# A change to a kernel

A Trainium2 kernel in Tile. Each change is traced through the code before it is run; then its result is given, and at the end why.

## The inputs

From the reference program:

~~~python
D_MODEL = 1024
BATCH = 1
SEQ = 512
DEPTH = 2
RET_HEADS = 4
RET_HEAD_DIM = 128
RET_WIDTH = RET_HEADS * RET_HEAD_DIM
RET_CHUNK = 128
ROPE_BASE = 10000.0
HGRN_HEADS = 4
HGRN_HEAD_DIM = 128
HGRN_WIDTH = HGRN_HEADS * HGRN_HEAD_DIM
HGRN_CHUNK = 32
CONV_WIDTH = 512
CONV_KERNEL = 31
N_BRANCH = 3
D_FF = 2816
FFN_CONV_KERNEL = 3
ALPHA = (2.0 * DEPTH) ** 0.25
BETA = (8.0 * DEPTH) ** -0.25
LN_EPS = 1e-5
IN_SEGMENTS = (RET_WIDTH,) * 4 + (HGRN_WIDTH,) * 4 + (CONV_WIDTH,) * 2 + (N_BRANCH * D_MODEL,)
D_IN = sum(IN_SEGMENTS)
VALUE_SEGMENTS = (2, 6, 8)
kernel_name = "hybrid_retention_hgrn2_conformer_deepnorm"
_first_inputs = setup_inputs
_narrow_inputs = setup_inputs
~~~

The reference program's inputs, by name, type and shape:

~~~text
x: float32 [1, 512, 1024]
c: float32 [1, 1024]
positions: int32 [1, 512]
w_ada: float32 [2, 1024, 6144]
b_ada: float32 [2, 6144]
w_in: float32 [2, 1024, 8192]
ret_norm_g: float32 [2, 512]
hgrn_lb_logits: float32 [2, 512]
hgrn_norm_g: float32 [2, 512]
conv_w: float32 [2, 31, 512]
conv_b: float32 [2, 512]
conv_ln_g: float32 [2, 512]
conv_ln_b: float32 [2, 512]
w_branch: float32 [2, 3, 512, 1024]
w_out: float32 [2, 1024, 1024]
ln1_g: float32 [2, 1024]
ln1_b: float32 [2, 1024]
ffn_w_up: float32 [2, 1024, 5632]
ffn_conv_w: float32 [2, 3, 5632]
ffn_conv_b: float32 [2, 5632]
ffn_w_down: float32 [2, 2816, 1024]
ln2_g: float32 [2, 1024]
ln2_b: float32 [2, 1024]
~~~

## The kernel

This version passes the check below. Lines that stand in the diff are not repeated here, as marked.

~~~python
import math
from contextlib import ExitStack
import numpy as np
import concourse.bass as bass
import concourse.tile as tile
from concourse import mybir
from concourse._compat import with_exitstack
F32 = mybir.dt.float32
F32R = mybir.dt.float32r
I32 = mybir.dt.int32
U8 = mybir.dt.uint8
AF = mybir.ActivationFunctionType
ALU = mybir.AluOpType
L = 2
D = 1024
S = 512
P = 128
KT = D // P
NH = 4
CW = 512
CK = 31
DFF = 2816
# ... lines 23 to 28 stand in the diff
CO, NCOL = {}, 0
for _n, _w in _COLS:
    CO[_n] = NCOL
    NCOL += _w
ADA_FIRST = [((1, j), (0, j)) for j in range(8)]
ADA_REST = ([((2, 2 * i), (2, 2 * i + 1)) for i in range(4)] + [((4, j), (3, j)) for j in range(8)]
            + [((5, 2 * i), (5, 2 * i + 1)) for i in range(4)])
ADA = ADA_FIRST + ADA_REST
def w_plan():
    plan = [("quad", k, [SEG["cb"], SEG["ca"], SEG["cb"] + 128, SEG["ca"] + 128]) for k in range(4)]
    for i in (2, 3):
        plan += [("in", SEG["cb"] + 128 * i), ("in", SEG["ca"] + 128 * i)]
    def tok(seg):
# ... lines 42 to 57 stand in the diff
W_PLAN = w_plan()
NW = len(W_PLAN)
@with_exitstack
def trunk(ctx, tc, xT, cT, pos, ada, wts, cols, lbl, rope_c, decay, hmask, outT):
    nc = tc.nc
    mm = nc.tensor.matmul
    act = nc.scalar.activation
    tt = nc.vector.tensor_tensor
    stt = nc.vector.scalar_tensor_tensor
    ts = nc.vector.tensor_scalar
    ptt = nc.gpsimd.tensor_tensor
    pts = nc.gpsimd.tensor_scalar
    const = ctx.enter_context(tc.tile_pool(name="const", bufs=1))
    wp = ctx.enter_context(tc.tile_pool(name="wp", bufs=1))
    bp = ctx.enter_context(tc.tile_pool(name="bp", bufs=1))
    pp = ctx.enter_context(tc.tile_pool(name="pp", bufs=1, space=bass.MemoryType.PSUM))
    n_ = [0]
# ... lines 75 to 84 stand in the diff
    def po():
        return pp.tile([P, S], F32, tag="po", name=nm("po"), bufs=2)
    def const_tile(shape, name, dt=F32):
        return const.tile(shape, dt, tag=name, name=name)
# ... lines 89 to 97 stand in the diff
    nc.gpsimd.memset(avg_c, 1.0 / 512)
    nc.gpsimd.memset(avg_x, 1.0 / 1024)
    cond = const_tile([P, KT], "cond")
    nc.sync.dma_start(cond, cT)
    act(cond, cond, AF.Silu)
    colt, modt = [], []
    for l in range(L):
        colt.append(const_tile([P, NCOL], f"cols{l}"))
        modt.append(const_tile([P, 48], f"mod{l}"))
    nc.sync.dma_start(colt[0], cols[0])
    def col(l, name, i):
        o = CO[name] + i
# ... lines 110 to 115 stand in the diff
            raw = wp.tile([P, 1024], F32, tag="adaraw", name=nm("ar"), bufs=2)
            nc.sync.dma_start(raw, ada[l, 2 * i + half])
            for k in range(4):
                kt = 4 * half + k
                src = raw[:, 256 * k:256 * (k + 1)]
                if kt == 0:
# ... lines 122 to 127 stand in the diff
        for h in range(2):
            s, j = ADA[i][h]
            o = s * 8 + j
            dst = modt[l][:, o:o + 1]
# ... lines 132 to 149 stand in the diff
            act(hi, src, AF.Copy)
        lo = big(F32R)
        tt(lo, src, hi.bitcast(F32), ALU.subtract)
        return hi, lo
    def mm3(dst, a, b, first, last):
# ... lines 155 to 191 stand in the diff
        stt(y, t, 1.5, y, ALU.add, ALU.mult)
        return y
    ropec = const_tile([P, 2], "ropec")
    nc.sync.dma_start(ropec, rope_c)
    CC = const_tile([P, S], "CC")
    SS = const_tile([P, S], "SS")
    def rope_tables():
        pi = big(I32)
        nc.sync.dma_start(pi, pos.partition_broadcast(P))
        ang, k, t = big(), big(), big()
        nc.vector.tensor_copy(ang, pi)
        ts(ang, ang, ropec[:, 0:1], None, ALU.mult)
# ... lines 204 to 214 stand in the diff
        ts(t, ang, -1.0, None, ALU.mult)
# ... lines 216 to 225 stand in the diff
        tt(l0, l0, mx, ALU.subtract)
        tt(l1, l1, mx, ALU.subtract)
        s0, s1 = lbt[:, 8:12], lbt[:, 12:16]
        tt(lbt[:, 16:20], l0, l1, ALU.subtract)
        act(s0, lbt[:, 16:20], AF.Sigmoid)
        act(s1, lbt[:, 16:20], AF.Sigmoid, scale=-1.0)
# ... lines 232 to 294 stand in the diff
            mm(z[:, sl], ke[:, sl], q[:, sl], start=True, stop=True)
        nc.vector.copy_predicated(pd, msk[:, 7 * 256:NM], z)
# ... lines 297 to 337 stand in the diff
        mm(o[:, 0:128], v[0][:, hs], pd[:, 0:128], start=False, stop=False)
        mm(o[:, 128:256], v[1][:, hs], pd[:, 128:256], start=False, stop=False)
        mm(o[:, 256:384], v[1][:, hs], pf[:, 384:512], start=False, stop=False)
        mm(o[:, 384:512], v[1][:, hs], pg[:, 0:128], start=False, stop=False)
# ... lines 342 to 504 stand in the diff
            for t2 in range(2):
# ... lines 506 to 589 stand in the diff
            out[i] = _ktile(w_in, 4 * p[1], 4, p[2], 256)
        elif p[0] == "br":
            out[i] = _ktile(w_branch[p[1]], 0, 4, 256 * p[2], 256)
        elif p[0] == "out":
            out[i] = _ktile(w_out, 0, 8, 128 * p[1], 128)
        elif p[0] == "up":
            out[i] = _ktile(w_up, 0, 8, 128 * p[1], 128)
        else:
            out[i] = down[p[1]].transpose(1, 0, 2).reshape(128, 1024)
    return out
def _ada_chunks(w):
    out = np.empty((48, 128, 1024), np.float32)
    for i, pair in enumerate(ADA):
        for half in range(2):
            o = out[2 * i + half].reshape(128, 4, 2, 128)
            for h, (s, j) in enumerate(pair):
                o[:, :, h, :] = _ktile(w, 4 * half, 4, 1024 * s + 128 * j, 128).reshape(128, 4, 128)
    return out
def _fcols(a):
    return a.reshape(-1, 128).T
def _shape_constants():
    p = np.arange(128)
    inv = np.float32(10000.0) ** (-np.arange(64, dtype=np.float32) / np.float32(64))
    rope_c = np.stack([inv[p % 64], np.where(p < 64, -1.0, 1.0)], axis=1).astype(np.float32)
    t = np.arange(512)
    rel = t[None, :] - p[:, None]
    decay = np.zeros((NH, 128, 512), np.float32)
    for h in range(NH):
        lg = math.log1p(-2.0 ** (-5.0 - h))
        decay[h] = np.where(rel >= 0, np.exp(lg * np.maximum(rel, 0)) * 128.0 ** -0.5, 0.0)
    hmask = np.zeros((128, 7 * 256 + 512), np.int32)
    for lev in range(7):
        m = 1 << lev
        tok = np.array([x for x in range(512) if (x // m) % 2 == 1]) % 128
        first = (p // m) % 2 == 0
        hmask[:, 256 * lev:256 * (lev + 1)] = (p[:, None] // (2 * m) == tok[None, :] // (2 * m)) & first[:, None]
    hmask[:, 7 * 256:] = p[:, None] == t[None, :] % 128
    return rope_c, decay, hmask
def kernel(**inputs):
    import concourse.bacc as _bacc
    from concourse.bass_utils import run_bass_kernel_spmd as _run
    a = {k: np.asarray(v) for k, v in inputs.items()}
    rope_c, decay, hmask = _shape_constants()
    cols = np.empty((L, 128, NCOL), np.float32)
    for l in range(L):
        parts = (("b_ada", a["b_ada"]), ("retg", a["ret_norm_g"]), ("hgg", a["hgrn_norm_g"]), ("cw", a["conv_w"]),
                 ("cb", a["conv_b"]), ("clg", a["conv_ln_g"]), ("clb", a["conv_ln_b"]), ("ln1g", a["ln1_g"]),
                 ("ln1b", a["ln1_b"]), ("fw", a["ffn_conv_w"]), ("fb", a["ffn_conv_b"]), ("ln2g", a["ln2_g"]),
                 ("ln2b", a["ln2_b"]))
        for name, v in parts:
            c = _fcols(v[l])
            cols[l, :, CO[name]:CO[name] + c.shape[1]] = c
    lg = a["hgrn_lb_logits"]
    arrays = {
        "xT": np.ascontiguousarray(a["x"][0].T.reshape(8, 128, 512)),
        "cT": np.ascontiguousarray(_fcols(a["c"][0])),
        "pos": np.ascontiguousarray(a["positions"][0]),
        "ada": np.stack([_ada_chunks(a["w_ada"][l]) for l in range(L)]),
        "wts": np.stack([_chunks(a["w_in"][l], a["w_branch"][l], a["w_out"][l], a["ffn_w_up"][l],
                                 a["ffn_w_down"][l]) for l in range(L)]),
        "cols": cols,
        "lbl": np.ascontiguousarray(np.concatenate([_fcols(lg[0]), _fcols(lg[1])], axis=1)),
        "rope_c": rope_c,
        "decay": decay,
        "hmask": hmask,
    }
    nc = _bacc.Bacc("TRN2", target_bir_lowering=False, num_devices=1)
    args = [nc.dram_tensor(n, v.shape, mybir.dt.from_np(v.dtype), kind="ExternalInput").ap()
            for n, v in arrays.items()]
    args.append(nc.dram_tensor("outT", (8, 128, 512), F32, kind="ExternalOutput").ap())
    with tile.TileContext(nc) as tc:
        trunk(tc, *args)
    r = _run(nc, [arrays], core_ids=[0])
    out = r.results[0]["outT"]
    return np.ascontiguousarray(out.reshape(1024, 512).T).reshape(1, 512, 1024)
~~~

## The check

Each version is built for the chip and then run in the instruction-level simulator with its race detector on. The run must end, and the outputs must be finite and agree with the reference within bounds. A version can fail by a data race, a semaphore race, a deadlock, NaN or inf, wrong values, a read of memory that it has not written, or a refusal by the build. The simulator fills memory that was never written with NaN and refuses most reads of bytes that still belong to an earlier tile. Tile gives a tile its slot at its first write; tiles of one tag take their slots in the order in which the code first writes them, while other ready work may be reordered; a deadlock over slots is found when the kernel is built.

## Change 1, to the kernel above

~~~diff
--- before.py
+++ after.py
@@ -23,6 +23,9 @@
 FT = DFF // P
 ALPHA = (2.0 * L) ** 0.25
 EPS = 1e-5
+NB = 48
+NHL = 4
+LA = 2
 SEG = {n: 512 * i for i, n in enumerate(("rq", "rk", "rv", "rg", "gq", "gf", "gi", "gg", "ca", "cb", "gates"))}
 _COLS = (("b_ada", 48), ("retg", 4), ("hgg", 4), ("cw", CK * 4), ("cb", 4), ("clg", 4), ("clb", 4),
          ("ln1g", 8), ("ln1b", 8), ("fw", 3 * 44), ("fb", 44), ("ln2g", 8), ("ln2b", 8))
@@ -42,16 +45,17 @@
         return [("tok", c, SEG[seg] + 256 * g) for g in range(2) for c in range(2)]
     plan += tok("gi")
     for i in range(NH):
-        plan += [("in", SEG["gq"] + 128 * i), ("in", SEG["gf"] + 128 * i), ("in", SEG["gg"] + 128 * i)]
+        plan += [("in", SEG["gf"] + 128 * i), ("in", SEG["gq"] + 128 * i), ("in", SEG["gg"] + 128 * i)]
     plan += tok("rv")
     for i in range(NH):
         plan += [("in", SEG["rq"] + 128 * i), ("in", SEG["rk"] + 128 * i), ("in", SEG["rg"] + 128 * i)]
-    for jp in range(4):
-        for b in range(3):
+    for b in (2, 1, 0):
+        for jp in range(4):
             c = SEG["gates"] + D * b + 256 * jp
             plan += [("in", c), ("in", c + 128), ("br", b, jp)]
     plan += [("out", j) for j in range(8)]
-    for j in range(FT):
+    plan += [("upq", k, [0, DFF, 128, DFF + 128]) for k in range(4)]
+    for j in range(2, FT):
         plan += [("up", j), ("up", FT + j)]
     plan += [("down", c) for c in range(FT)]
     return plan
@@ -75,10 +79,11 @@
     def nm(s):
         n_[0] += 1
         return f"{s}{n_[0]}"
-    NB = 48
     def big(dt=F32, w=S):
         return bp.tile([P, w], dt, tag="B", name=nm("b"), bufs=NB)
-    def pm(w=S):
+    def hbuf():
+        return bp.tile([P, S], F32R, tag="H", name=nm("h"), bufs=16)
+    def pm():
         return pp.tile([P, S], F32, tag="pm", name=nm("pm"), bufs=4)
     def ps():
         return pp.tile([P, S], F32, tag="ps", name=nm("ps"), bufs=2)
@@ -89,9 +94,9 @@
     avg_h = const_tile([P, P], "avg_h")
     avg_c = const_tile([P, P], "avg_c")
     avg_x = const_tile([P, P], "avg_x")
-    avg_4 = avg_c
     one_c = const_tile([P, 1], "one_c")
     eps_c = const_tile([P, 1], "eps_c")
+    warm = const_tile([P, 1], "warm")
     nc.vector.memset(one_c, 1.0)
     nc.vector.memset(eps_c, EPS)
     nc.gpsimd.memset(avg_h, 1.0 / 128)
@@ -110,6 +115,24 @@
         return colt[l][:, o:o + 1]
     def mod(l, s, j):
         return modt[l][:, s * 8 + j:s * 8 + j + 1]
+    heads, fill = [], []
+    credit = [0.0]
+    def step(queue, g):
+        try:
+            return next(g)
+        except StopIteration:
+            queue.remove(g)
+            return 0.0
+    def tick(us):
+        credit[0] = min(credit[0] + us, 4.0)
+        for g in heads[:2]:
+            credit[0] -= step(heads, g)
+        while fill and credit[0] > 0:
+            credit[0] -= step(fill, fill[0])
+    def drain(queue, left=0):
+        while len(queue) > left:
+            for g in queue[:2]:
+                step(queue, g)
     def ada_pair(l, i):
         acc = big(w=256)
         for half in range(2):
@@ -122,6 +145,7 @@
                     ts(acc, src, cond[:, 0:1], None, ALU.mult)
                 else:
                     stt(acc, src, cond[:, kt:kt + 1], acc, ALU.mult, ALU.add)
+                yield 0.34
         q = ps()
         for h in range(2):
             mm(q[:, h:h + 1], acc[:, 128 * h:128 * (h + 1)], one_c, start=True, stop=True)
@@ -132,18 +156,27 @@
             tt(dst, q[:, h:h + 1], col(l, "b_ada", o), ALU.add)
             if s in (1, 4):
                 ts(dst, dst, 1.0, None, ALU.add)
-    wpos = [0]
-    def chunk(l, kind):
-        i = wpos[0]
-        wpos[0] = (i + 1) % NW
-        assert W_PLAN[i][0] == kind, (W_PLAN[i], kind)
-        raw = wp.tile([P, 1024], F32, tag="raw", name=nm("wr"), bufs=3)
-        nc.sync.dma_start(raw, wts[l, i])
-        hi = wp.tile([P, 1024], F32R, tag="hi", name=nm("wh"), bufs=4)
-        lo = wp.tile([P, 1024], F32R, tag="lo", name=nm("wl"), bufs=4)
-        act(hi, raw, AF.Copy)
-        tt(lo, raw, hi.bitcast(F32), ALU.subtract)
-        return hi, lo
+        yield 0.3
+    wnext = [0]
+    ready = []
+    def prefetch(n=1):
+        for _ in range(n):
+            if wnext[0] == L * NW:
+                return
+            l, i = divmod(wnext[0], NW)
+            wnext[0] += 1
+            raw = wp.tile([P, 1024], F32, tag="raw", name=nm("wr"), bufs=3)
+            nc.sync.dma_start(raw, wts[l, i])
+            hi = wp.tile([P, 1024], F32R, tag="hi", name=nm("wh"), bufs=NHL)
+            lo = wp.tile([P, 1024], F32R, tag="lo", name=nm("wl"), bufs=NHL)
+            act(hi, raw, AF.Copy)
+            tt(lo, raw, hi.bitcast(F32), ALU.subtract)
+            ready.append((W_PLAN[i][0], (hi, lo)))
+    def chunk(kind, ahead=LA):
+        prefetch(ahead + 1 - len(ready))
+        k, w = ready.pop(0)
+        assert k == kind, (k, kind)
+        return w
     def split(src, hi=None):
         if hi is None:
             hi = big(F32R)
@@ -155,37 +188,45 @@
         mm(dst, a[0], b[0], start=first, stop=False)
         mm(dst, a[0], b[1], start=False, stop=False)
         mm(dst, a[1], b[0], start=False, stop=last)
-    def wsl(w, o, n=128):
+    def sl2(w, o, n=128):
         return [t[:, o:o + n] for t in w]
-    def proj(w, xs):
+    def proj(w, xs, us=1.5):
         q = pm()
-        for k in range(len(xs)):
-            mm3(q, wsl(w, 128 * k), xs[k], k == 0, k == len(xs) - 1)
+        n = len(xs)
+        for k in range(n):
+            mm3(q, sl2(w, 128 * k), xs[k], k == 0, k == n - 1)
+            if k % 4 == 3:
+                tick(us)
         return q
-    def proj_quad(l, hs):
+    HALVES = ((0, 256), (256, 512))
+    def proj_quad(kind, hs):
         qs = [pm() for _ in range(4)]
-        for c in range(4):
-            w = chunk(l, "quad")
-            for k in range(2):
-                kt = 2 * c + k
-                for n in range(4):
-                    mm3(qs[n], wsl(w, 512 * k + 128 * n), hs[kt], kt == 0, kt == KT - 1)
+        ws = []
+        for hf, (a, b) in enumerate(HALVES):
+            for c in range(4):
+                if hf == 0:
+                    ws.append(chunk(kind, 0))
+                for k in range(2):
+                    kt = 2 * c + k
+                    for n in range(4):
+                        mm3(qs[n][:, a:b], sl2(ws[c], 512 * k + 128 * n), sl2(hs[kt], a, b - a),
+                            hf == 0 and kt == 0, hf == 1 and kt == KT - 1)
         return qs
-    def proj_tok(l, hs):
+    def proj_tok(hs):
         for g in range(2):
-            w = [chunk(l, "tok") for _ in range(2)]
+            w = [chunk("tok", LA - 1), chunk("tok", LA - 1)]
             for tp in range(2):
                 q = pm()
                 for t2 in range(2):
                     tk = 2 * tp + t2
                     dst = q[:, 256 * t2:256 * (t2 + 1)]
                     for kt in range(KT):
-                        a = [t[:, 128 * tk:128 * (tk + 1)] for t in hs[kt]]
-                        mm3(dst, a, wsl(w[kt // 4], 256 * (kt % 4), 256), kt == 0, kt == KT - 1)
+                        mm3(dst, sl2(hs[kt], 128 * tk), sl2(w[kt // 4], 256 * (kt % 4), 256),
+                            kt == 0, kt == KT - 1)
+                    tick(1.5)
                 yield g, tp, q
     def rstd(v, w=S):
-        y = big()[:, :w]
-        t = big()[:, :w]
+        y, t = big()[:, :w], big()[:, :w]
         act(y, v, AF.Abs_reciprocal_sqrt, bias=eps_c)
         stt(t, v, EPS, y, ALU.add, ALU.mult)
         stt(t, t, -0.5, y, ALU.mult, ALU.mult)
@@ -204,11 +245,13 @@
         magic = 1.5 * 2.0 ** 23
         ts(k, ang, 1.0 / (2 * math.pi), magic, ALU.mult, ALU.add)
         ts(k, k, magic, None, ALU.subtract)
+        yield 1.5
         c1 = 6.28125
         c2 = float(np.float32(round((2 * math.pi - c1) * 2 ** 21) / 2 ** 21))
         c3 = float(np.float32(2 * math.pi - c1 - c2))
         for c in (c1, c2, c3):
             stt(ang, k, -c, ang, ALU.mult, ALU.add)
+            yield 0.6
         ts(ang, ang, 3.1415925, -3.1415925, ALU.min, ALU.max)
         act(SS, ang, AF.Sin)
         ts(SS, SS, ropec[:, 1:2], None, ALU.mult)
@@ -216,10 +259,16 @@
         tt(t, t, ang, ALU.min)
         ts(t, t, math.pi / 2, None, ALU.add)
         act(CC, t, AF.Sin)
+        yield 2.0
     lbt = const_tile([P, 24], "lbt")
     NM = 7 * 256 + 512
     msk = const_tile([P, NM], "msk", U8)
-    def lower_bounds():
+    def tables():
+        for o in range(0, NM, S):
+            w = min(S, NM - o)
+            mi = big(I32, w)
+            nc.sync.dma_start(mi, hmask[:, o:o + w])
+            nc.gpsimd.tensor_copy(msk[:, o:o + w], mi)
         nc.sync.dma_start(lbt[:, 0:8], lbl)
         l0, l1, mx = lbt[:, 0:4], lbt[:, 4:8], lbt[:, 8:12]
         tt(mx, l0, l1, ALU.max)
@@ -232,63 +281,83 @@
         tt(s1, s0, s1, ALU.add)
         tt(lbt[:, 16:20], s1, s0, ALU.subtract)
         ts(lbt[:, 20:24], lbt[:, 16:20], -1.0, 1.0, ALU.mult, ALU.add)
+        nc.sync.dma_start(colt[1], cols[1])
     def conv_gate(qb, qa):
         sg = big()
         act(sg, qb, AF.Sigmoid)
         tt(sg, qa, sg, ALU.mult)
         return sg
-    def conv_taps(l, i, u):
+    def conv_taps(l, i, u, out):
         acc = big()
+        out.append(acc)
         ts(acc, u, col(l, "cw", 4 * (CK - 1) + i), col(l, "cb", i), ALU.mult, ALU.add)
         for d in range(1, CK):
             stt(acc[:, d:S], u[:, 0:S - d], col(l, "cw", 4 * (CK - 1 - d) + i), acc[:, d:S], ALU.mult, ALU.add)
-        return acc
-    def conv_norm(l, acc):
-        def total(ts_, m):
+            yield 0.6
+    def conv_norm(l, acc, out):
+        def total(ts_):
             a, b = big(), big()
             ptt(a, ts_[0], ts_[1], ALU.add)
             ptt(b, ts_[2], ts_[3], ALU.add)
             ptt(a, a, b, ALU.add)
+            return a
+        def mean(a):
             q = po()
-            mm(q, m, a, start=True, stop=True)
+            mm(q, avg_c, a, start=True, stop=True)
             return q
-        mu = total(acc, avg_c)
+        a = total(acc)
+        yield 1.5
+        yield 1.5
+        mu = mean(a)
+        yield 1.0
         sq = []
         for a in acc:
             tt(a, a, mu, ALU.subtract)
             s = big()
             act(s, a, AF.Square)
             sq.append(s)
-        r = rstd(total(sq, avg_c))
-        out = []
+            yield 0.6
+        a = total(sq)
+        yield 1.5
+        yield 1.5
+        v = mean(a)
+        yield 1.0
+        r = rstd(v)
+        yield 1.8
         for i, a in enumerate(acc):
             tt(a, a, r, ALU.mult)
             act(a, a, AF.Silu, bias=col(l, "clb", i), scale=col(l, "clg", i))
             out.append(split(a))
-        return out
-    def head_out(l, o, gname, h, sg):
+            yield 1.2
+    def head_out(l, o, gname, h, sg, out):
         sq = big()
         act(sq, o, AF.Square)
+        u = big()
+        stt(u, o, col(l, gname, h), sg, ALU.mult, ALU.mult)
+        yield 0.6
         v = po()
         mm(v, avg_h, sq, start=True, stop=True)
+        yield 0.0
         r = rstd(v)
-        u = big()
-        stt(u, o, col(l, gname, h), sg, ALU.mult, ALU.mult)
         tt(u, u, r, ALU.mult)
-        return split(u)
-    def hgrn_head(l, h, qq, qf, qg, v):
-        q, f, ke, qe, F = big(), big(), big(), big(), big()
-        act(q, qq, AF.Silu)
+        out[h] = split(u)
+        yield 3.0
+    def hgrn_gates(l, h, qq, qf, qg):
+        q, f, ke, sg = big(), big(), big(), big()
         act(f, qf, AF.Sigmoid)
         act(ke, qf, AF.Sigmoid, scale=-1.0)
-        sg = big()
+        act(q, qq, AF.Silu)
         act(sg, qg, AF.Silu)
         if l > 0:
             ts(f, f, lbt[:, 20 + h:21 + h], lbt[:, 16 + h:17 + h], ALU.mult, ALU.add)
             ts(ke, ke, lbt[:, 20 + h:21 + h], None, ALU.mult)
+        return q, f, ke, sg
+    def hgrn_head(l, h, q, f, ke, sg, v, out):
+        qe, F = big(), big()
         tt(qe, q, f, ALU.mult)
         pd, pf, pg = big(), big(), big(w=256)
         nc.gpsimd.memset(pd, 0.0)
+        yield 0.6
         z = ps()
         for i in range(4):
             sl = slice(128 * i, 128 * (i + 1))
@@ -297,41 +366,43 @@
         fm, fo = f, 0
         m, lev = 1, 0
         while m <= 256:
+            z = ps()
             if m <= 64:
-                z = ps()
                 for i in range(4):
                     sl = slice(128 * i, 128 * (i + 1))
                     rhs = qe[:, sl].rearrange("p (b two m) -> p b two m", two=2, m=m)[:, :, 1, :]
                     mm(z[:, 64 * i:64 * (i + 1)], ke[:, sl], rhs, start=True, stop=True)
+            elif m == 128:
+                mm(z[:, 0:128], ke[:, 0:128], qe[:, 128:256], start=True, stop=True)
+                mm(z[:, 128:256], ke[:, 256:384], qe[:, 384:512], start=True, stop=True)
+            else:
+                mm(z[:, 0:256], ke[:, 0:128], qe[:, 256:512], start=True, stop=True)
+                mm(z[:, 256:512], ke[:, 128:256], qe[:, 256:512], start=True, stop=True)
+            if m < 256:
+                nb = 256 // m
+                qv = qe.rearrange("p (b two m) -> p b two m", two=2, m=m)
+                kv = ke.rearrange("p (b two m) -> p b two m", two=2, m=m)
+                fv = fm[:, fo:fo + 2 * nb].rearrange("p (b two) -> p b two", two=2)
+                tt(qv[:, :, 1, :], qv[:, :, 1, :], fv[:, :, 0:1].broadcast_to([P, nb, m]), ALU.mult)
+                tt(kv[:, :, 0, :], kv[:, :, 0, :], fv[:, :, 1:2].broadcast_to([P, nb, m]), ALU.mult)
+                if m < 128:
+                    fn = 512 - 512 // m
+                    tt(F[:, fn:fn + nb], fv[:, :, 0], fv[:, :, 1], ALU.mult)
+                    fm, fo = F, fn
+            if m <= 64:
                 dst = pd.rearrange("p (b two m) -> p b two m", two=2, m=m)[:, :, 1, :]
                 nc.vector.copy_predicated(
                     dst, msk[:, 256 * lev:256 * (lev + 1)].rearrange("p (b m) -> p b m", m=m),
                     z[:, 0:256].rearrange("p (b m) -> p b m", m=m))
             elif m == 128:
-                z = ps()
-                mm(z[:, 0:128], ke[:, 0:128], qe[:, 128:256], start=True, stop=True)
-                mm(z[:, 128:256], ke[:, 256:384], qe[:, 384:512], start=True, stop=True)
                 act(pf[:, 0:128], z[:, 0:128], AF.Copy)
                 act(pg[:, 128:256], z[:, 128:256], AF.Copy)
             else:
-                z = ps()
-                mm(z[:, 0:256], ke[:, 0:128], qe[:, 256:512], start=True, stop=True)
-                mm(z[:, 256:512], ke[:, 128:256], qe[:, 256:512], start=True, stop=True)
                 act(pf[:, 128:384], z[:, 0:256], AF.Copy)
                 act(pf[:, 384:512], z[:, 256:384], AF.Copy)
                 act(pg[:, 0:128], z[:, 384:512], AF.Copy)
-                break
-            nb = 256 // m
-            qv = qe.rearrange("p (b two m) -> p b two m", two=2, m=m)
-            kv = ke.rearrange("p (b two m) -> p b two m", two=2, m=m)
-            fv = fm[:, fo:fo + 2 * nb].rearrange("p (b two) -> p b two", two=2)
-            tt(qv[:, :, 1, :], qv[:, :, 1, :], fv[:, :, 0:1].broadcast_to([P, nb, m]), ALU.mult)
-            tt(kv[:, :, 0, :], kv[:, :, 0, :], fv[:, :, 1:2].broadcast_to([P, nb, m]), ALU.mult)
-            if m < 128:
-                fn = 512 - 512 // m
-                tt(F[:, fn:fn + nb], fv[:, :, 0], fv[:, :, 1], ALU.mult)
-                fm, fo = F, fn
             m, lev = 2 * m, lev + 1
+            yield 1.2
         o = po()
         hs = slice(128 * h, 128 * (h + 1))
         mm(o[:, 128:512], v[0][:, hs], pf[:, 0:384], start=True, stop=False)
@@ -342,163 +413,159 @@
         mm(o[:, 256:384], v[2][:, hs], pd[:, 256:384], start=False, stop=False)
         mm(o[:, 384:512], v[2][:, hs], pg[:, 128:256], start=False, stop=False)
         mm(o[:, 384:512], v[3][:, hs], pd[:, 384:512], start=False, stop=True)
-        return head_out(l, o, "hgg", h, sg)
+        yield from head_out(l, o, "hgg", h, sg, out)
     def rope(q):
-        sw, t, o = big(), big(), big()
+        sw, o = big(), big()
         act(sw[0:64, :], q[64:128, :], AF.Copy)
         act(sw[64:128, :], q[0:64, :], AF.Copy)
-        tt(t, q, CC, ALU.mult)
+        tt(o, q, CC, ALU.mult)
         ptt(sw, sw, SS, ALU.mult)
-        tt(o, t, sw, ALU.add)
+        tt(o, o, sw, ALU.add)
         return o
-    def ret_head(l, h, qq, qk, qg, v):
-        q, k = rope(qq), rope(qk)
-        sg = big()
-        act(sg, qg, AF.Silu)
+    def ret_head(l, h, q, k, sg, v, out):
         dm = big()
         nc.sync.dma_start(dm, decay[h])
+        yield 0.0
         pt = []
         for j in range(4):
             w = S - 128 * j
             z = ps()
             mm(z[:, 0:w], k[:, 128 * j:128 * (j + 1)], q[:, 128 * j:S], start=True, stop=True)
-            a = big()
-            tt(a[:, 0:w], z[:, 0:w], dm[:, 0:w], ALU.mult)
+            a = big(w=w)
+            tt(a, z[:, 0:w], dm[:, 0:w], ALU.mult)
             pt.append(a)
+            yield 0.1 + w / 960
         o = po()
         hs = slice(128 * h, 128 * (h + 1))
         for j in range(4):
-            mm(o[:, 128 * j:S], v[j][:, hs], pt[j][:, 0:S - 128 * j], start=j == 0, stop=j == 3)
-        return head_out(l, o, "retg", h, sg)
+            mm(o[:, 128 * j:S], v[j][:, hs], pt[j], start=j == 0, stop=j == 3)
+        yield from head_out(l, o, "retg", h, sg, out)
     X = [const_tile([P, S], f"x{j}") for j in range(8)]
+    gbt = const_tile([P, 32], "gbt")
     class Norm:
-        def __init__(self, l, g_seg):
-            self.l, self.g = l, g_seg
-            self.acc = None
-        def add(self, j, q):
-            l = self.l
-            x = X[j]
-            g = mod(l, self.g, j)
-            if j < 4:
-                stt(x, q, g, x, ALU.mult, ALU.add)
-                if j == 0:
-                    self.sum4 = x
-                else:
-                    a = big()
-                    ptt(a, self.sum4, x, ALU.add)
-                    self.sum4 = a
-                if j == 3:
-                    z = po()
-                    mm(z, avg_4, self.sum4, start=True, stop=True)
-                    self.s = big()
-                    act(self.s, z, AF.Copy)
-                    for i in range(8):
-                        tt(X[i], X[i], self.s, ALU.subtract)
-                        if i < 4:
-                            self.stat(i)
+        def __init__(self, l, seg):
+            self.l, self.seg = l, seg
+            act(warm, eps_c, AF.Abs_reciprocal_sqrt)
+        def add(self, j, q, a=0, b=S):
+            x = X[j][:, a:b]
+            stt(x, q, mod(self.l, self.seg, j), x, ALU.mult, ALU.add)
+            if j >= 4:
+                self.stat(j, a, b)
+            elif j == 1:
+                self.sum = big()
+                ptt(self.sum, X[0], X[1], ALU.add)
+            elif j > 1:
+                ptt(self.sum, self.sum, x, ALU.add)
+            if j == 3:
+                z = po()
+                mm(z, avg_c, self.sum, start=True, stop=True)
+                s = self.sum
+                act(s, z, AF.Copy)
+                for i in (4, 0, 1, 2, 3, 5, 6, 7):
+                    tt(X[i], X[i], s, ALU.subtract)
+                for i in range(4):
+                    self.stat(i)
+        def stat(self, i, a=0, b=S):
+            x = X[i][:, a:b]
+            if i == 0:
+                self.sd, self.sq = big(), big()
+                act(self.sq, x, AF.Square)
                 return
-            stt(x, q, g, x, ALU.mult, ALU.add)
-            self.stat(j)
-        def stat(self, i):
-            sq = big()
-            act(sq, X[i], AF.Square)
-            if i == 0:
-                self.sd, self.sq = X[0], sq
+            sq = big()[:, a:b]
+            act(sq, x, AF.Square)
+            if i < 4 or b - a == S:
+                ptt(self.sd[:, a:b], X[0] if i == 1 else self.sd[:, a:b], x, ALU.add)
+                ptt(self.sq[:, a:b], self.sq[:, a:b], sq, ALU.add)
                 return
-            if i < 7:
-                a, b = big(), big()
-                ptt(a, self.sd, X[i], ALU.add)
-                ptt(b, self.sq, sq, ALU.add)
-                self.sd, self.sq = a, b
-                return
-            self.zd, self.zq = po(), po()
-            mm(self.zd, avg_x, self.sd, start=True, stop=False)
-            mm(self.zd, avg_x, X[7], start=False, stop=True)
-            mm(self.zq, avg_x, self.sq, start=True, stop=False)
-            mm(self.zq, avg_x, sq, start=False, stop=True)
-        def finish(self):
-            d2 = big()
+            if not getattr(self, "open", False):
+                self.zd, self.zq = po()[:, a:b], po()[:, a:b]
+                mm(self.zd, avg_x, self.sd[:, a:b], start=True, stop=False)
+                mm(self.zq, avg_x, self.sq[:, a:b], start=True, stop=False)
+                self.open = True
+            mm(self.zd, avg_x, x, start=False, stop=i == 7)
+            mm(self.zq, avg_x, sq, start=False, stop=i == 7)
+            if i == 7:
+                self.open = False
+        def finish(self, a, b):
+            d2 = big()[:, :b - a]
             act(d2, self.zd, AF.Square)
-            v = big()
+            xs = [x[:, a:b] for x in X]
+            v = d2
             tt(v, self.zq, d2, ALU.subtract)
-            r = rstd(v)
-            m2 = big()
-            tt(m2, self.zd, r, ALU.mult)
-            for j in range(8):
-                tt(X[j], X[j], r, ALU.mult)
-                tt(X[j], X[j], m2, ALU.subtract)
+            y, t = big()[:, :b - a], big()[:, :b - a]
+            act(y, v, AF.Abs_reciprocal_sqrt, bias=eps_c)
+            for x in xs[:3]:
+                tt(x, x, self.zd, ALU.subtract)
+            stt(t, v, EPS, y, ALU.add, ALU.mult)
+            stt(t, t, -0.5, y, ALU.mult, ALU.mult)
+            stt(y, t, 1.5, y, ALU.add, ALU.mult)
+            for j, x in enumerate(xs):
+                if j >= 3:
+                    tt(x, x, self.zd, ALU.subtract)
+                tt(x, x, y, ALU.mult)
                 yield j
-    gbt = const_tile([P, 32], "gbt")
-    def norm_to_h(l, nrm, gname, bname, lm, sc, sh):
-        hs = []
+    def affine(l, gname, bname, lm, sc, sh):
         for j in range(8):
             G, B = gbt[:, j:j + 1], gbt[:, 8 + j:9 + j]
             tt(G, col(l, gname, j), mod(lm, sc, j), ALU.mult)
             stt(B, col(l, bname, j), mod(lm, sc, j), mod(lm, sh, j), ALU.mult, ALU.add)
-        ga, ba = gbt[:, 16:24], gbt[:, 24:32]
         o = CO[gname]
-        ts(ga, colt[l][:, o:o + 8], ALPHA, None, ALU.mult)
+        ts(gbt[:, 16:24], colt[l][:, o:o + 8], ALPHA, None, ALU.mult)
         o = CO[bname]
-        ts(ba, colt[l][:, o:o + 8], ALPHA, None, ALU.mult)
-        for j in nrm.finish():
+        ts(gbt[:, 24:32], colt[l][:, o:o + 8], ALPHA, None, ALU.mult)
+    def norm_to_h(nrm, hs, a, b):
+        for j in nrm.finish(a, b):
+            x = X[j][:, a:b]
             G, B = gbt[:, j:j + 1], gbt[:, 8 + j:9 + j]
-            hi, lo, f = hbuf(), hbuf(), big()
-            act(hi, X[j], AF.Identity, bias=B, scale=G)
-            act(f, X[j], AF.Identity, bias=B, scale=G)
+            if a == 0:
+                hs.append((hbuf(), hbuf()))
+            hi, lo = sl2(hs[j], a, b - a)
+            f = big()[:, :b - a]
+            act(hi, x, AF.Identity, bias=B, scale=G)
+            pts(f, x, G, B, ALU.mult, ALU.add)
             tt(lo, f, hi.bitcast(F32), ALU.subtract)
-            act(X[j], X[j], AF.Identity, bias=ba[:, j:j + 1], scale=ga[:, j:j + 1])
-            hs.append((hi, lo))
-        return hs
-    def hbuf():
-        return bp.tile([P, S], F32R, tag="H", name=nm("h"), bufs=16)
+        for j in range(8):
+            x = X[j][:, a:b]
+            act(x, x, AF.Identity, bias=gbt[:, 24 + j:25 + j], scale=gbt[:, 16 + j:17 + j])
     hs = []
     for j in range(8):
         nc.sync.dma_start(X[j], xT[j])
-        ada_pair(0, j)
+        for _ in ada_pair(0, j):
+            pass
+        if j % 2 == 0:
+            prefetch()
         hi, lo, f = hbuf(), hbuf(), big()
         act(hi, X[j], AF.Identity, bias=mod(0, 0, j), scale=mod(0, 1, j))
         act(f, X[j], AF.Identity, bias=mod(0, 0, j), scale=mod(0, 1, j))
         tt(lo, f, hi.bitcast(F32), ALU.subtract)
         pts(X[j], X[j], ALPHA, None, ALU.mult)
         hs.append((hi, lo))
-    pend = [(0, i) for i in range(8, 24)] + [(1, i) for i in range(24)]
-    def background(n=1):
-        for _ in range(n):
-            if pend:
-                ada_pair(*pend.pop(0))
     for l in range(L):
-        qs = proj_quad(l, hs)
-        us = [conv_gate(qs[0], qs[1]), conv_gate(qs[2], qs[3])]
-        acc = [conv_taps(l, i, us[i]) for i in range(2)]
+        qs = proj_quad("quad", hs)
+        acc, u_a, u_b, u_c = [], [None] * NH, [None] * NH, []
+        fill.append(conv_taps(l, 0, conv_gate(qs[0], qs[1]), acc))
+        fill.append(conv_taps(l, 1, conv_gate(qs[2], qs[3]), acc))
         if l == 0:
-            nc.sync.dma_start(colt[1], cols[1])
-            for o in range(0, NM, S):
-                w = min(S, NM - o)
-                mi = big(I32, w)
-                nc.sync.dma_start(mi, hmask[:, o:o + w])
-                nc.vector.tensor_copy(msk[:, o:o + w], mi)
-            lower_bounds()
+            tables()
         for i in (2, 3):
-            qb = proj(chunk(l, "in"), hs)
-            qa = proj(chunk(l, "in"), hs)
-            acc.append(conv_taps(l, i, conv_gate(qb, qa)))
+            qb = proj(chunk("in"), hs)
+            qa = proj(chunk("in"), hs)
+            fill.append(conv_taps(l, i, conv_gate(qb, qa), acc))
         v = [big() for _ in range(4)]
-        for g, tp, q in proj_tok(l, hs):
+        for g, tp, q in proj_tok(hs):
             for t2 in range(2):
                 act(v[2 * tp + t2][:, 256 * g:256 * (g + 1)], q[:, 256 * t2:256 * (t2 + 1)], AF.Copy)
-        u_b = []
         for h in range(NH):
-            qq = proj(chunk(l, "in"), hs)
-            qf = proj(chunk(l, "in"), hs)
-            qg = proj(chunk(l, "in"), hs)
-            u_b.append(hgrn_head(l, h, qq, qf, qg, v))
-            if l == 0:
-                background()
-        u_c = conv_norm(l, acc)
-        if l == 0:
-            rope_tables()
+            drain(heads, 1)
+            qf = proj(chunk("in"), hs)
+            qq = proj(chunk("in"), hs)
+            qg = proj(chunk("in"), hs)
+            heads.append(hgrn_head(l, h, *hgrn_gates(l, h, qq, qf, qg), v, u_b))
+            if l == 0 and h == 1:
+                fill.append(rope_tables())
+        fill.append(conv_norm(l, acc, u_c))
         v = [big() for _ in range(4)]
-        for g, tp, q in proj_tok(l, hs):
+        for g, tp, q in proj_tok(hs):
             qv = q.rearrange("p (t h d) -> p t h d", h=2, d=128)
             sm = bp.tile([P, 4], F32, tag="sm", name=nm("sm"), bufs=2)
             nc.vector.tensor_reduce(sm, q.rearrange("p (a d) -> p a d", d=128), mybir.AxisListType.X, ALU.add)
@@ -506,84 +573,112 @@
                 stt(v[2 * tp + t2][:, 256 * g:256 * (g + 1)].rearrange("p (h d) -> p h d", d=128),
                     sm[:, 2 * t2:2 * t2 + 2].unsqueeze(2).broadcast_to([P, 2, 128]), -1.0 / 128,
                     qv[:, t2], ALU.mult, ALU.add)
-        u_a = []
         for h in range(NH):
-            qq = proj(chunk(l, "in"), hs)
-            qk = proj(chunk(l, "in"), hs)
-            qg = proj(chunk(l, "in"), hs)
-            u_a.append(ret_head(l, h, qq, qk, qg, v))
-            if l == 0:
-                background(2)
-        us = (u_a, u_b, u_c)
-        ys = []
-        for jp in range(4):
-            y = [big(), big()]
-            for b in range(3):
+            drain(heads, 1)
+            q = rope(proj(chunk("in"), hs))
+            k = rope(proj(chunk("in"), hs))
+            qg = proj(chunk("in"), hs)
+            sg = big()
+            act(sg, qg, AF.Silu)
+            heads.append(ret_head(l, h, q, k, sg, v, u_a))
+        drain(fill)
+        if l == 0:
+            fill.extend(ada_pair(0, i) for i in range(8, 20))
+        ys = [None] * 8
+        for b, us in ((2, u_c), (1, u_b), (0, u_a)):
+            for jp in range(4):
                 sg = []
                 for t in range(2):
-                    q = proj(chunk(l, "in"), hs)
+                    q = proj(chunk("in"), hs)
                     s = big()
                     act(s, q, AF.Sigmoid)
                     sg.append(s)
-                w = chunk(l, "br")
+                if b == 2 and jp == 1:
+                    drain(heads)
+                w = chunk("br")
                 for t in range(2):
+                    j = 2 * jp + t
                     q = pm()
                     for k in range(4):
-                        mm3(q, wsl(w, 256 * k + 128 * t), us[b][k], k == 0, k == 3)
+                        mm3(q, sl2(w, 256 * k + 128 * t), us[k], k == 0, k == 3)
+                    tick(1.0)
+                    tt(sg[t], q, sg[t], ALU.mult)
+                    if b == 2:
+                        ys[j] = sg[t]
+                    else:
+                        tt(ys[j], ys[j], sg[t], ALU.add)
                     if b == 0:
-                        tt(y[t], q, sg[t], ALU.mult)
-                    else:
-                        tt(sg[t], q, sg[t], ALU.mult)
-                        tt(y[t], y[t], sg[t], ALU.add)
-            ys += [split(y[0]), split(y[1])]
-            if l == 0:
-                background(4)
+                        ys[j] = split(ys[j])
+        drain(fill)
+        affine(l, "ln1g", "ln1b", l, 4, 3)
         nrm = Norm(l, 2)
-        for j in range(8):
-            nrm.add(j, proj(chunk(l, "out"), ys))
-        hs = norm_to_h(l, nrm, "ln1g", "ln1b", l, 4, 3)
+        for j in range(6):
+            nrm.add(j, proj(chunk("out"), ys))
+        w = [chunk("out", 1), chunk("out", 0)]
+        hs = []
+        for a, b in HALVES:
+            for j in (6, 7):
+                q = pm()[:, a:b]
+                for k in range(8):
+                    mm3(q, sl2(w[j - 6], 128 * k), sl2(ys[k], a, b - a), k == 0, k == 7)
+                nrm.add(j, q, a, b)
+            if a == 0:
+                prefetch(2)
+            norm_to_h(nrm, hs, a, b)
+        if l == 0:
+            fill.extend(ada_pair(0, i) for i in range(20, 24))
+            fill.extend(ada_pair(1, i) for i in range(24))
         gs = []
-        for j in range(FT):
-            t = []
-            for i in (j, FT + j):
-                q = proj(chunk(l, "up"), hs)
-                a = big()
-                act(a, q, AF.Identity, bias=col(l, "fb", i), scale=col(l, "fw", 88 + i))
-                stt(a[:, 1:S], q[:, 0:S - 1], col(l, "fw", 44 + i), a[:, 1:S], ALU.mult, ALU.add)
-                stt(a[:, 2:S], q[:, 0:S - 2], col(l, "fw", i), a[:, 2:S], ALU.mult, ALU.add)
-                t.append(a)
+        def ffn_conv(i, q):
+            a = big()
+            act(a, q, AF.Identity, bias=col(l, "fb", i), scale=col(l, "fw", 88 + i))
+            stt(a[:, 1:S], q[:, 0:S - 1], col(l, "fw", 44 + i), a[:, 1:S], ALU.mult, ALU.add)
+            stt(a[:, 2:S], q[:, 0:S - 2], col(l, "fw", i), a[:, 2:S], ALU.mult, ALU.add)
+            return a
+        def ffn_act(t):
             act(t[0], t[0], AF.Silu)
             tt(t[1], t[0], t[1], ALU.mult)
             gs.append(split(t[1]))
-            if l == 0:
-                background()
+        qs = proj_quad("upq", hs)
+        for j in range(2):
+            ffn_act([ffn_conv(FT * s + j, qs[2 * j + s]) for s in range(2)])
+        for j in range(2, FT):
+            ffn_act([ffn_conv(FT * s + j, proj(chunk("up"), hs)) for s in range(2)])
+        drain(fill)
+        if l == 0:
+            affine(l, "ln2g", "ln2b", 1, 1, 0)
         nrm = Norm(l, 5)
-        w, wi = None, -1
+        hs = []
+        held = []
         for j in range(8):
-            q = pm()
-            for k in range(FT):
-                ci, cs = divmod(j * FT + k, 8)
-                if ci != wi:
-                    w, wi = chunk(l, "down"), ci
-                mm3(q, wsl(w, 128 * cs), gs[k], k == 0, k == FT - 1)
-            nrm.add(j, q)
-        if l == 0:
-            hs = norm_to_h(l, nrm, "ln2g", "ln2b", 1, 1, 0)
-        else:
-            for j in nrm.finish():
-                o = big()
-                act(o, X[j], AF.Identity, bias=col(l, "ln2b", j), scale=col(l, "ln2g", j))
-                nc.sync.dma_start(outT[j], o)
+            parts = HALVES if j == 7 else ((0, S),)
+            for a, b in parts:
+                q = pm()[:, a:b]
+                for k in range(FT):
+                    ci, cs = divmod(j * FT + k, 8)
+                    if not held or ci > held[-1][0]:
+                        held.append((ci, chunk("down", LA if j < 7 else 0)))
+                    w = [h[1] for h in held if h[0] == ci][0]
+                    mm3(q, sl2(w, 128 * cs), sl2(gs[k], a, b - a), k == 0, k == FT - 1)
+                held = held[-3:]
+                nrm.add(j, q, a, b)
+                if j == 7 and l == 0:
+                    norm_to_h(nrm, hs, a, b)
+                elif j == 7:
+                    for i in nrm.finish(a, b):
+                        o = big()[:, :b - a]
+                        act(o, X[i][:, a:b], AF.Identity, bias=col(l, "ln2b", i), scale=col(l, "ln2g", i))
+                        nc.sync.dma_start(outT[i][:, a:b], o)
 def _ktile(w, k0, nk, c0, n):
     return w[128 * k0:128 * (k0 + nk), c0:c0 + n].reshape(nk, 128, n).transpose(1, 0, 2).reshape(128, nk * n)
 def _chunks(w_in, w_branch, w_out, w_up, w_down):
     out = np.empty((NW, 128, 1024), np.float32)
     down = w_down.reshape(FT, 128, 8, 128).transpose(2, 0, 1, 3).reshape(FT, 8, 128, 128)
     for i, p in enumerate(W_PLAN):
-        if p[0] == "quad":
+        if p[0] in ("quad", "upq"):
             o = out[i].reshape(128, 2, 4, 128)
             for n, c in enumerate(p[2]):
-                o[:, :, n, :] = _ktile(w_in, 2 * p[1], 2, c, 128).reshape(128, 2, 128)
+                o[:, :, n, :] = _ktile(w_in if p[0] == "quad" else w_up, 2 * p[1], 2, c, 128).reshape(128, 2, 128)
         elif p[0] == "in":
             out[i] = _ktile(w_in, 0, 8, p[1], 128)
         elif p[0] == "tok":
~~~

### Trace

1. Hunks in order.
- Constants NB, NHL, LA are added.
- W_PLAN is reordered: gf before gq, branches outermost, and "upq" added.
- `hbuf` moves up and gains tag "H"; `avg_4` is dropped and `warm` added.
- The queues `heads` and `fill` appear, with `tick` and `drain`. `ada_pair` becomes a generator.
- `prefetch`/`chunk` use tags raw (3), hi (4) and lo (4).
- `proj` ticks; `proj_quad` runs in two column halves; `proj_tok` ticks.
- `rope_tables`, `conv_taps`, `conv_norm`, `head_out`, `hgrn_head` and `ret_head` become generators. `lower_bounds` becomes `tables`.
- `Norm` is rewritten with halves in tag po (2 banks), plus `affine` and `norm_to_h`.
- The main loop queues the conv, rope and ada work. The down loop uses `held`, and `_chunks` handles "upq".

2. Weight order. The loop calls quad x4, in x4, tok x4, then (qf, qq, qg) x4, matching gf, gq, gg. Next come tok, then rq, rk, rg. The branch loop `for b, us in ((2, u_c), (1, u_b), (0, u_a))` matches `for b in (2, 1, 0)`. "upq" columns 0, DFF, 128, DFF+128 land in qs[0..3], and `qs[2 * j + s]` with `FT * s + j` picks the same columns. The order agrees.

3. Do weight slots run short? Before the first quad, four prefetches (j = 0, 2, 4, 6) fill `ready`. `chunk(kind, 0)` calls prefetch(1 - 4), an empty range. Four are held in 4 slots. In the "in" loops one is current and two are ahead, which is 3. For tok, two are held and one is ready. At the last "out" pair two are held, and `prefetch(2)` makes 4. In down j=7, chunks 19, 20, 21 are held with ahead 0; the second half finds them because `held = held[-3:]` keeps exactly those. Nothing exceeds 4.

4. Two halves of one bank in `proj_quad`. The start flag is `hf == 0 and kt == 0`. The Trainium skill's PSUM page says a first_mm clears written bits over the whole 2 KiB bank, and that a matmul without it overwrites where bits are clear. Columns 256 to 511 therefore get their bits cleared by half 0, then are overwritten at half 1's first write and accumulated afterwards. Half 0's sums are untouched.

5. Which queued work must be finished before which read? Three consumers exist. `rope` reads CC and SS. `conv_norm` reads all four acc tiles. The branch loop reads u_c, u_b and u_a. CC and SS are written only in `rope_tables`: `act(SS, ang, AF.Sin)`, `ts(SS, SS, ropec[:, 1:2], None, ALU.mult)` and `act(CC, t, AF.Sin)`. That generator is queued by `if l == 0 and h == 1: fill.append(rope_tables())`, and its body does not run until `fill` reaches it.

6. What is ahead of it? `tick` serves only `fill[0]`, so the order is taps 0, taps 1, taps 2, taps 3, rope, norm. `conv_taps` runs `for d in range(1, CK)` with `yield 0.6`: 30 yields, or 18.0 per generator and 72.0 for four. The CC write needs all 72.0, then 1.5 + 3 x 0.6, before its last segment runs.

7. How much credit is given by the first `q = rope(proj(chunk("in"), hs))` in layer 0? `proj` over 8 tiles ticks at k = 3 and 7, 1.5 each, so 3.0 per proj.
- `proj_quad`: no ticks.
- Four projs for i = 2, 3: 12.0.
- `proj_tok` for gi: 2 x 2 x 2 ticks of 1.5, so 12.0. Running sum 24.0.
- Four hgrn heads with three projs each: 36.0. Running sum 60.0.
- `proj_tok` for rv: 12.0, then the first ret proj 3.0. Gross 75.0.

8. What do the heads take out? An hgrn head yields 0.6, nine times 1.2, then 0.6, 0.0 and 3.0: 13 steps costing 15.0, and the 14th ends it.
- During h=1, head 0 takes six steps, 6.6.
- `drain(heads, 1)` at h=2 finishes head 0 in 8 rounds and moves head 1 by 8 steps, without touching credit.
- During h=2, head 1 takes 1.2 + 1.2 + 0.6 + 0.0 + 3.0 = 6.0 and ends.
- During h=3, head 2 takes 6.6.
- During the rv `proj_tok`, head 2's steps 7 to 13 cost 8.4, and head 3's first 8 steps cost 0.6 + 7 x 1.2 = 9.0, so 17.4.
- The first ret proj's two ticks let head 3 take 2.4.
The total is 39.0. Net for `fill` is about 36, and before the rv stage the peak was 60.0 - 19.2 = 40.8, plus at most one overshooting 0.6. That is taps 0 and 1 finished (36.0) and some eight steps of taps 2.

9. Does a drain of `fill` close the gap? Drains before the ret loop are all `drain(heads, 1)`. The first `drain(fill)` stands after the `for h in range(NH)` loop of ret heads. `tables()` writes msk, lbt and colt[1], not CC or SS. The definitions `CC = const_tile([P, S], "CC")` only name the tiles. Nothing writes them earlier.

10. So the first ret projection traces `tt(o, q, CC, ALU.mult)` and `ptt(sw, sw, SS, ALU.mult)` with no write of CC or SS traced before them. Dependencies follow the traced order; a write traced later becomes a write after the read and cannot supply it. The read finds never-written memory (or a tile with no slot). This depends on no timing, since the credit numbers are build-time Python constants.

11. `drain` itself. It steps `queue[:2]` together. At `drain(fill)` in layer 0, ret heads cost 5.33 each, so the ret loop's 36.0 gross cannot lift the net past 72. Taps 3 is therefore still unfinished. Rope lasts six rounds beside it, then `conv_norm` becomes the second entry beside taps 3. Its `ptt(b, ts_[2], ts_[3], ALU.add)` then reads acc[3] after only part of its 31 taps. That would give finite wrong values, but it is traced later than step 10.

12. Remaining places. In `Norm`, stat 0 creates sd and the i == 1 case reads X[0] instead, so sd is written before it is read. At i = 4 both po tiles open whole; at i = 7 in halves, `self.open` is already true. Are the half writes legal with zd as the whole tile? `mm(self.zd, avg_x, x, ...)` needs matching widths, and tiles 4 and 5, added at full width, take `b - a == S` into the Pool sum. So do j = 4, 5 in ln1 and 4 to 6 in ln2, and zd opens only in halves. Widths agree.

13. Weighing. The unwritten CC/SS read is certain on every schedule and is met first; the partial conv sum follows behind it. The forecast is a read of never-written memory at the first retention head of layer 0.

Verdict before the run: it reads memory that it has not written, or goes out of bounds (chance of passing: 4 in 100).

### Result

The version read memory that it had not written, or went out of bounds.

~~~text
RuntimeError: Attempt to read data for sbuf tensor CC_88 (id: 18) accessed memory that's uninitialized
~~~

## Trying a fix

Steps 5 to 10 found this fault: the message's CC_88 is the tile that step 10 sees read before any traced write. The repair must finish `rope_tables` before the first retention `rope`, and also drain `fill` in order, which cures step 11's partial convolution sum.

~~~diff
--- before.py
+++ after.py
@@ -132,5 +132,5 @@
     def drain(queue, left=0):
         while len(queue) > left:
-            for g in queue[:2]:
+            for g in queue[:1 if queue is fill else 2]:
                 step(queue, g)
     def ada_pair(l, i):
@@ -563,5 +563,8 @@
             heads.append(hgrn_head(l, h, *hgrn_gates(l, h, qq, qf, qg), v, u_b))
             if l == 0 and h == 1:
-                fill.append(rope_tables())
+                tabs = rope_tables()
+                fill.insert(0, tabs)
+        while l == 0 and tabs in fill:
+            step(fill, tabs)
         fill.append(conv_norm(l, acc, u_c))
         v = [big() for _ in range(4)]
~~~

The tables are interleaved from the third HGRN head on, and the loop before `conv_norm` is queued traces every remaining write of CC and SS. Draining `fill` one generator at a time completes all 31 taps of acc[3] before the norm starts. The tables add four B tiles while roughly 30 others are live, below 48. The remaining risk is a deadlock over B or po slots in the rewritten norm, where 44 gs tiles stay live, or a value error hidden so far. Chance of passing: 77 in 100.

The patched version passed the check.

The run confirms that CC and SS are now written before they are read; the patched version was not run on a chip. The patch cures the fault. It gives up stepping two `fill` generators together in a drain, and the tables now delay the remaining taps. By the credit count the front insert alone writes the tables in time, while the added loop makes that independent of the count.

## Why change 1 failed

The deciding rule comes from the code: a dependency can only follow a write that is traced before its read. The old kernel was protected because it called `rope_tables()` outright before the retention loop. A chip would be harmed too, since the rotation of the layer 0 heads would multiply by leftover SBUF bytes (not run).

The trace in hindsight. The forecast was right, by the right cause: steps 6 to 10 decided it, and the 75.0, 39.0, 36 and 40.8 recount exactly.

Step 12 is false at "At i = 4 both po tiles open whole; at i = 7 in halves, `self.open` is already true". Tiles 4 and 5 go to Pool. The po tiles open at width 256, at i = 6 in ln1 and at i = 7 in ln2. The clause on `self.open` holds at i = 7 in ln1, but in ln2 it is false on entry to the first half of i = 7. The step's own end half corrects this.

Step 1 is false where it says that `hbuf` "gains tag "H"": the removed `hbuf` already had `tag="H"` and 16 buffers, and only its place changed. `NB = 48` was likewise moved out of `trunk`, not added. Neither bears on the fault.

Step 5's "Three consumers exist" is also false: `affine` and `Norm.add` read `modt` columns that the queued `ada_pair` generators write. Each of those reads comes after a `drain(fill)`, so the omission changed nothing.

The result settles step 10's doubt between unwritten memory and a missing slot.

Step 11's second fault holds by recount: about 56.5 net credit before `drain(fill)`, so taps 3 is some five steps in (not run). The patched version lacks it, because `queue[:1 if queue is fill else 2]` drains `fill` one generator at a time.

To carry over. When a direct call becomes a generator on a budgeted queue, add up the credit granted before the first reader and the cost of everything ahead of it, and look for a drain in between. Check also that a drain does not step a consumer beside its unfinished producer.
